# A change to a kernel

A Trainium2 kernel in raw Bass for eight cores. Each change is traced through the code before it is run; then its result is given, and at the end why.

## The inputs

From the reference program:

~~~python
D_MODEL = 1024
BATCH = 4
SEQ = 4096
DEPTH = 1
DEC_BATCH = 16
DEC_SEQ = 16
PAST_LEN = 4096
CHUNK = 64
D_MIX = D_MODEL
D_POOL = D_MIX // 2
D_CONV = D_MIX - D_POOL
POOL_WINDOWS = (2, 4, 8, 16)
N_POOL_GROUPS = len(POOL_WINDOWS)
POOL_GROUP = D_POOL // N_POOL_GROUPS
POOL_HIST = max(POOL_WINDOWS) - 1
CONV_WIDTH = 31
CONV_HIST = CONV_WIDTH - 1
D_IN = 2 * D_POOL + 3 * D_CONV
RMS_EPS = 1e-6
LN_EPS = 1e-5
kernel_name = "hymba_pool_conformer_stream"
def setup_inputs(seed: int = 0) -> dict:
    key = jax.random.key(seed)
    ks = jax.random.split(key, 16)
    f32 = jnp.float32
    nrm = lambda k, s: jax.random.normal(k, s, f32)
    return {
        'x_prompt': nrm(ks[0], (BATCH, SEQ, D_MODEL)),
        'x_sample': nrm(ks[1], (DEC_BATCH, DEC_SEQ, D_MODEL)),
        'cache_pool': nrm(ks[2], (DEPTH, DEC_BATCH, POOL_HIST, D_POOL)),
        'cache_conv': 0.5 * nrm(ks[3], (DEPTH, DEC_BATCH, CONV_HIST, D_CONV)),
        'norm_g': 1.0 + 0.05 * nrm(ks[4], (DEPTH, D_MODEL)),
        'w_in': nrm(ks[5], (DEPTH, D_MODEL, D_IN)) * D_MODEL ** -0.5,
        'pool_mix': nrm(ks[6], (DEPTH, N_POOL_GROUPS, POOL_GROUP, POOL_GROUP)) * POOL_GROUP ** -0.5,
        'pool_scale': 1.0 + 0.1 * nrm(ks[7], (DEPTH, D_POOL)),
        'dw_w': nrm(ks[8], (DEPTH, CONV_WIDTH, D_CONV)) * CONV_WIDTH ** -0.5,
        'dw_b': 0.02 * nrm(ks[9], (DEPTH, D_CONV)),
        'ln_g': 1.0 + 0.05 * nrm(ks[10], (DEPTH, D_CONV)),
        'ln_b': 0.02 * nrm(ks[11], (DEPTH, D_CONV)),
        'pw_w': nrm(ks[12], (DEPTH, D_CONV, D_CONV)) * D_CONV ** -0.5,
        'pw_b': 0.02 * nrm(ks[13], (DEPTH, D_CONV)),
        'w_out': nrm(ks[14], (DEPTH, D_MIX, D_MODEL)) * D_MIX ** -0.5,
        'final_g': 1.0 + 0.05 * nrm(ks[15], (D_MODEL,)),
    }
~~~

## The kernel

This version passes the check below. Parts that the changes do not touch are left out, as marked.

~~~python
import functools
from contextlib import ExitStack
import numpy as np
import concourse.bass as bass
import concourse.mybir as mybir
from concourse.bass_utils import run_bass_kernel_spmd
F32 = mybir.dt.float32
BF16 = mybir.dt.bfloat16
ALU = mybir.AluOpType
AF = mybir.ActivationFunctionType
class Sched:
    def __init__(self, nc):
        self.nc = nc
        self.ops = []
        self.last_w = {}
        self.readers = {}
        self.last_dma = {}
        self.cur_batch = {}
        self.batch_last = {}
        self.over = []
    def op(self, eng, fn, reads=(), writes=(), dma=None, batch=None):
        idx = len(self.ops)
        deps = set()
        for k in reads:
            if k in self.last_w:
                deps.add(self.last_w[k])
        for k in writes:
            if k in self.last_w:
                deps.add(self.last_w[k])
            deps.update(self.readers.get(k, ()))
            if k not in self.last_w:
                for new, olds in self.over:
                    if k.startswith(new):
                        for old in olds:
                            if old in self.last_w:
                                deps.add(self.last_w[old])
                            deps.update(self.readers.get(old, ()))
        same_batch = (batch is not None and self.cur_batch.get(dma) == batch)
        if dma is not None and dma in self.last_dma and not same_batch:
            deps.add(self.last_dma[dma])
        deps.discard(idx)
        self.ops.append(dict(eng=eng, fn=fn, deps=deps, dma=dma, batch=batch))
        if batch is not None:
            self.cur_batch[dma] = batch
            self.batch_last[(dma, batch)] = idx
        if dma is not None:
            self.last_dma[dma] = idx
        for k in writes:
            self.last_w[k] = idx
            self.readers[k] = set()
        for k in reads:
            self.readers.setdefault(k, set()).add(idx)
        return idx
    def emit(self, stack):
# ... lines 55 to 98 left out
        for st in cnt:
            nm = ('d_' + st[1]) if isinstance(st, tuple) else ('e_' + st)
            sems[st] = stack.enter_context(nc.semaphore(nm))
        nwait = 0
        for i, o in enumerate(ops):
# ... lines 104 to 115 left out
            if isinstance(st, tuple):
                ins.then_inc(sems[st], 16)
            elif i in signal:
                ins.then_inc(sems[st], 1)
        return dict(n_ops=len(ops), n_waits=nwait, n_signal=len(signal))
NPH = 16
NQ = 4
TAU = 128
VT = 130
UT = 129
WINS = (2, 4, 8, 16)
NTAP = 31
NG = 64
GCH = 8
NCHUNK = 8
EPS_RMS = 1e-6
EPS_LN = 1e-5
NPP = 153
NHG = 4
NXA = 8
def build_program():
    nc = bass.Bass("TRN2", target_bir_lowering=False)
    def din(name, shape):
        return nc.dram_tensor(name, list(shape), F32, kind="ExternalInput").ap()
    def dout(name, shape):
        return nc.dram_tensor(name, list(shape), F32, kind="ExternalOutput").ap()
# ... lines 142 to 152 left out
    wt_d = din("wtab", (128, NCHUNK, 384))
    pp_d = din("pp", (128, NPP))
    id_d = din("ident", (128, 128))
    yp_d = dout("yp", (2048, 1024))
    ys_d = dout("ys", (32, 1024))
    st_d = dout("states", (128, 540))
    vd_d = nc.dram_tensor("vdram", [NQ, 512, 4 * VT], BF16, kind="Internal").ap()
    base = (nc.sbuf_base + 63) // 64 * 64
    top = nc.sbuf_usable_end
    with ExitStack() as st:
        def at(off, name, shape, dt):
            n = 1
            for s_ in shape[1:]:
                n *= s_
            n *= 2 if dt == BF16 else 4
            off = (off + 31) // 32 * 32
            assert base + off + n <= top, (name, base + off + n, top)
            return nc.alloc_sbuf_tensor_at(name, list(shape), dt, offset=base + off), off + n
        o = 0
        HT, o = at(o, "HT", (128, NQ, 8, 512), BF16)
        z_win = o
        WIN, o = at(o, "WIN", (128, 20, 1024), BF16)
        WOUT, z = at(z_win, "WOUT", (128, 8, 1024), BF16)
# ... lines 176 to 180 left out
        STG = {}
# ... lines 182 to 187 left out
        MIXC = [None, None]
        MIXC[0], z = at(z_vs, "MIXC0", (128, 4, 512), BF16)
        MIXC[1], z = at(z, "MIXC1", (128, 4, 512), BF16)
        assert z <= o
        z_u = o
        U, o = at(o, "U", (128, 4, NPH, UT), F32)
        CO, z = at(z_u, "CO", (128, NPH, 512), F32)
        assert z <= o
        z_a = o
        XA = []
        for k in range(4):
            t, o = at(o, "XA%d" % k, (128, 1024), F32)
            XA.append(t)
        HG = []
        for k in range(NHG):
            t, o = at(o, "HG%d" % k, (128, 1024), BF16)
            HG.append(t)
        THH, o = at(o, "THH", (128, 4, 64), F32)
        SGPH, o = at(o, "SGPH", (128, 4, 32), F32)
        PRODS, o = at(o, "PRODS", (128, 2, 16, NTAP), F32)
        PSA, o = at(o, "PSA", (128, 2, 32), F32)
        ONE, o = at(o, "ONE", (1, 128), F32)
        PSB, o = at(o, "PSB", (128, 2, 32), F32)
        PL, z = at(z_a, "PL", (128, 4, NPH, TAU), BF16)
        z_p = z
        PA, z = at(z, "PA", (128, NPH, UT), F32)
        PB, z = at(z, "PB", (128, NPH, UT), F32)
        o = max(o, z)
        SGC = [None, None]
        SGC[0], z = at(z_p, "SGC0", (128, 4, 512), F32)
        SGC[1], z = at(z, "SGC1", (128, 4, 512), F32)
        assert z <= o
        z_v = o
        VST = [None, None]
        VST[0], o = at(o, "VST0", (128, 4, 4, VT), BF16)
        VST[1], o = at(o, "VST1", (128, 4, 4, VT), BF16)
        TH = [None, None]
        TH[0], o = at(o, "TH0", (128, 512), F32)
        TH[1], o = at(o, "TH1", (128, 512), F32)
        SGP = [None] * 4
        SGP[2], z = at(z_v, "SGP2", (128, 512), F32)
        SGP[3], z = at(z, "SGP3", (128, 512), F32)
        SGP[0], z = at(o - 4096, "SGP0", (128, 512), F32)
        SGP[1], z = at(z, "SGP1", (128, 512), F32)
        assert z <= o
        LNOT, z = at(z_v, "LNOT", (128, 4, 512), BF16)
        LNZH, z = at(z, "LNZH", (32, 512), F32)
        ST, z = at(z, "ST", (128, 540), F32)
        assert z <= o - 4096
        assert z <= o
        z_w = o
        WT = [None] * 4
        for k in range(3):
            WT[k], o = at(o, "WT%d" % k, (128, 24, 128), BF16)
        z = z_w
        for k in range(4, NXA):
            t, z = at(z, "XA%d" % k, (128, 1024), F32)
            XA.append(t)
        XR = [None] * 4
        z = z_w
        for k in range(4):
            XR[k], z = at(z, "XR%d" % k, (128, 1024), F32)
        assert z <= o
        GB, z = at(o, "GB", (128, 1024), F32)
        WT[3], o = at(o, "WT3", (128, 24, 128), BF16)
        WTAB = [None, None]
        WTAB[0], o = at(o, "WTAB0", (128, 24, 16), F32)
        WTAB[1], o = at(o, "WTAB1", (128, 24, 16), F32)
        FGB, z = at(z_win + 24576, "FGB", (128, 1024), F32)
        ID32, o = at(o, "ID32", (128, 128), F32)
        IDB, o = at(o, "IDB", (128, 128), BF16)
        PP, o = at(o, "PP", (128, NPP), F32)
        o = (o + 31) // 32 * 32
        NEGH, o = at(o, "NEGH", (128, 4), F32)
        STAT, o = at(o, "STAT", (128, 72), F32)
        BNS, o = at(o, "BNS", (128, 17, 6), F32)
        MV, o = at(o, "MV", (128, 17, 2), F32)
# ... lines 265 to 273 left out
        XH, o = at(o, "XH", (64, 1024), F32)
        HTH, o = at(o, "HTH", (128, 8, 64), BF16)
        US, o = at(o, "US", (128, 4, 2, 32), F32)
        VS32, o = at(o, "VS32", (128, 4, 2, 48), F32)
        PLS, o = at(o, "PLS", (128, 4, 32), BF16)
        PMW, o = at(o, "PMW", (128, 4, 128), BF16)
        z = 2048
        SGCH, o = at(o, "SGCH", (128, 4, 32), F32)
        COS, o = at(o, "COS", (128, 4, 32), F32)
        MIXPH, o = at(o, "MIXPH", (128, 4, 32), BF16)
        MIXCH, z = at(z, "MIXCH", (128, 4, 32), BF16)
        LNOTH, z = at(z, "LNOTH", (128, 4, 32), BF16)
        o_end = o
        PSB_ = [st.enter_context(nc.psum_tensor("PS%d" % s, [128, 512], F32)) for s in range(8)]
        PSH = [p.bitcast(BF16)[:] for p in PSB_]
        S = Sched(nc)
        k_win = ['WIN%d' % m for m in range(12)]
        k_u = ['U%dq%d' % (c, q) for c in range(4) for q in range(4)] + ['U%dh' % c for c in range(4)]
        k_a = ['XA%d' % k for k in range(NXA)] + ['HG%d' % k for k in range(NHG)] + ['PSA', 'PSB', 'PRS', 'ONE'] + \
            ['THH%d' % c for c in range(4)] + ['SGPH%d' % c for c in range(4)]
        k_v = ['VST%dc%d' % (s, c) for s in range(2) for c in range(4)] + ['VST0h', 'VST1h', 'TH0', 'TH1']
        k_w = ['WT%d_%d' % (s, j) for s in range(4) for j in range(8)]
        k_v0 = ['VST0c%d' % c for c in range(4)] + ['VST0h']
        k_v1 = ['VST1c%d' % c for c in range(4)] + ['VST1h']
        k_h0 = ['HT%d' % p for p in range(4)]
        for p in range(8, 16):
            S.over.append(('HT%d' % p, ['STG%d' % m for m in (8, 9, 10, 11)]))
        for m in (12, 16):
            S.over.append(('WIN%d' % m, ['STG%d' % i for i in (0, 4, 1, 5)]))
        for q in range(4):
            S.over.append(('VS%d' % q, ['STG%d' % i for i in (2, 6, 3, 7)]))
        for new, olds in (
                ('WOUT', k_win), ('PWW', k_win), ('DWB', k_win),
                ('MIXC', ['VS%d' % q for q in range(4)]), ('CO', k_u),
                ('PL', k_a), ('PA', k_a), ('PB', k_a), ('SGC', ['PA', 'PB']),
                ('SGP0', ['TH0']), ('SGP1', ['TH1']), ('SGP2', k_v0), ('SGP3', k_v0),
                ('LNOT', k_v0 + ['SGP2', 'SGP3']), ('LNZH', k_v0 + k_v1), ('XR', k_w),
                ('WT0_', ['XA%d' % k for k in range(4, NXA)]), ('WT1_', ['XA%d' % k for k in range(4, NXA)]),
                ('WT2_', ['XA%d' % k for k in range(4, NXA)]), ('WT3_', ['GB']), ('STO', k_v1),
                ('FGB', ['WIN12']),
                ('JUNKB', k_h0),
                ('MIXCH', k_h0), ('THLNO', k_h0), ('T16', [])):
            S.over.append((new, olds))
        held = set()
        cnt = dict(ps=0, hg=0, th=0, sgp=0, lt=0)
        def psum():
            while cnt['ps'] % 8 in held:
                cnt['ps'] += 1
            i = cnt['ps'] % 8
            cnt['ps'] += 1
            return i, 'PS%d' % i
        def r3(ap, a):
            return ap.rearrange("p (a b) -> p a b", a=a)
        def load(dst, src, key, chan, eng='sp', extra=()):
            S.op(eng, lambda e: e.dma_start(out=dst, in_=src), writes=[key] + list(extra), dma=chan)
        def act(out, in_, func, reads, writes, **kw):
            S.op('act', lambda e: e.activation(out=out, in_=in_, func=func, **kw), reads=reads, writes=writes)
        def tt(out, a, b, op, reads, writes, eng='dve'):
            S.op(eng, lambda e: e.tensor_tensor(out=out, in0=a, in1=b, op=op), reads=reads, writes=writes)
        def ts(out, a, s1, op0, reads, writes, s2=None, op1=None, eng='dve'):
            if op1 is None:
                S.op(eng, lambda e: e.tensor_scalar(out=out, in0=a, scalar1=s1, scalar2=None, op0=op0),
                     reads=reads, writes=writes)
            else:
                S.op(eng, lambda e: e.tensor_scalar(out=out, in0=a, scalar1=s1, scalar2=s2, op0=op0, op1=op1),
                     reads=reads, writes=writes)
        def stt(out, a, s, b, op0, op1, reads, writes):
            S.op('dve', lambda e: e.scalar_tensor_tensor(out=out, in0=a, scalar=s, in1=b, op0=op0, op1=op1),
                 reads=reads, writes=writes)
        def mm(out, lhsT, rhs, start, stop, reads, writes):
            S.op('pe', lambda e: e.matmul(out, lhsT=lhsT, rhs=rhs, start=start, stop=stop),
                 reads=reads, writes=writes)
        def tr(out, in_, ident, reads, writes):
            S.op('pe', lambda e: e.transpose(out=out, in_=in_, identity=ident), reads=reads, writes=writes)
        MU, MVB, MVA, MGP, MGC = 8, 0, 4, 12, 16
        wkey = {}
        def load_win(lo, hi, chan):
            for m in range(lo, hi):
                wkey[m] = 'WIN%d' % lo
            S.op('pool', lambda e: e.dma_start(out=WIN[:, lo:hi, :],
                                               in_=win_d[:, lo:hi].rearrange("p m k c -> p m (k c)")),
                 writes=['WIN%d' % lo], dma=chan)
        def stage_win(m, eng):
            load(STG[m][:], win_d[:, m].rearrange("p k c -> p (k c)"), 'STG%d' % m, 'w%d' % m, eng)
        def cast_win(m, eng):
            wkey[m] = 'WIN%d' % m
            S.op(eng, lambda e: e.tensor_copy(out=WIN[:, m, :], in_=STG[m][:]), reads=['STG%d' % m],
                 writes=['WIN%d' % m])
        def wk(m, k):
            return WIN[:, m, k * 128:(k + 1) * 128]
        xt_d = xp_d.rearrange("(t p) d -> p t d", p=NPH)
        def load_x(p, eng='sp'):
            s = p % NXA
            load(XA[s][:], xt_d[p], 'XA%d' % s, 'xa%d' % s, eng)
# ... lines 368 to 375 left out
        def stat(i, kind):
            c = i * 4 + kind
            return STAT[:, c:c + 1], 'ST%d' % c
        def rms(i, xt, xk, a, npart, junk, junkk):
            ss, ssk = stat(i, a)
            rs, rsk = stat(i, a + 1)
            S.op('act', lambda e: e.activation(out=junk, in_=xt, func=AF.Square, scale=1.0 / 32.0,
                                               accum_out=ss[0:npart, :]),
                 reads=[xk, 'STAT'], writes=[ssk, junkk])
            ts(ss[0:npart, :], ss[0:npart, :], EPS_RMS, ALU.add, [ssk], [ssk])
            tt(rs[0:npart, :], ss[0:npart, :], NEGH[0:npart, 0:1], ALU.pow, [ssk, 'NEGH', 'STAT'], [rsk], eng='pool')
            return rs, rsk
        def pre(p):
            n = 64 if p == 'h' else 128
            i = 16 if p == 'h' else p
            xt = XH[0:64, :] if p == 'h' else XA[p % NXA][:]
            xk = 'XH' if p == 'h' else 'XA%d' % (p % NXA)
            h = cnt['hg'] % NHG
            cnt['hg'] += 1
            rs, rsk = rms(i, xt, xk, 0, n, HG[h][0:n, :], 'HG%d' % h)
            hg_of[p] = h
            stt(HG[h][0:n, :], xt, rs[0:n, :], GB[0:n, :], ALU.mult, ALU.mult, [xk, rsk, 'GB'], ['HG%d' % h])
        def trans(p):
            n = 64 if p == 'h' else 128
            h = hg_of[p]
            b, bk = psum()
            for k in range(8):
                tr(PSH[b][:, k * n:(k + 1) * n], HG[h][0:n, k * 128:(k + 1) * 128], IDB[0:n, 0:n],
                   ['HG%d' % h, 'IDB'], [bk])
            if p == 'h':
                act(HTH[:], r3(PSH[b][:, 0:512], 8), AF.Copy, [bk], ['HTH'])
            else:
                q, pq = p // 4, p % 4
                act(HT[:, q, :, pq * 128:(pq + 1) * 128], r3(PSH[b], 8), AF.Copy, [bk], ['HT%d' % p])
        def proj(q, m):
# ... lines 411 to 419 left out
            return PSB_[b], bk
        def u_unit(q, c):
            acc, bk = proj(q, MU + c)
            if q == 'h':
                act(US[:, c, :, 16:32], r3(acc[:, 0:32], 2), AF.Copy, [bk], ['USn%d' % c])
                act(U[:, c, :, 0:1], acc[:, 32:64].rearrange("p (a b) -> p a b", b=2)[:, :, 1:2], AF.Copy,
                    [bk], ['U%dh' % c])
            else:
                act(U[:, c, 4 * q:4 * q + 4, 1:UT], r3(acc[:], 4), AF.Copy, [bk], ['U%dq%d' % (c, q)])
        def u_tiles(q):
            bs = [psum() for _ in range(4)]
            held.update(b for b, _ in bs)
            def tile(j, cs=(0, 1, 2, 3)):
                for c in cs:
                    for k in range(8):
                        mm(PSB_[bs[c][0]][:, j * 128:(j + 1) * 128], wk(MU + c, k),
                           HT[:, q, k, j * 128:(j + 1) * 128], k == 0, k == 7, [wkey[MU + c], 'HT%d' % (4 * q + j)],
                           [bs[c][1]])
            def out():
                for c in range(4):
                    act(U[:, c, 4 * q:4 * q + 4, 1:UT], r3(PSB_[bs[c][0]][:], 4), AF.Copy, [bs[c][1]],
                        ['U%dq%d' % (c, q)])
                    held.discard(bs[c][0])
            return tile, out
        def v_unit(q, c):
            acc, bk = proj(q, MVB + c)
            if q == 'h':
                act(THH[:, c, :], acc[:, 0:64], AF.Tanh, [bk], ['THH%d' % c], scale=0.5)
                acc2, bk2 = proj(q, MVA + c)
                stt(VS32[:, c, :, 32:48], r3(THH[:, c, 0:32], 2), 1.0, r3(acc2[:, 0:32], 2), ALU.add, ALU.mult,
                    [bk2, 'THH%d' % c], ['VSn%d' % c])
                stt(VH[:, c, :, :], THH[:, c, 32:64].rearrange("p (a b) -> p a b", b=2), 1.0,
                    acc2[:, 32:64].rearrange("p (a b) -> p a b", b=2), ALU.add, ALU.mult,
                    [bk2, 'THH%d' % c], ['VH%d' % c])
                return
            t = cnt['th'] % 2
            cnt['th'] += 1
            act(TH[t][:], acc[:], AF.Tanh, [bk], ['TH%d' % t], scale=0.5)
            acc2, bk2 = proj(q, MVA + c)
            s = q % 2
            th3, ac3 = r3(TH[t][:], 4), r3(acc2[:], 4)
            stt(VST[s][:, c, :, 2:VT], th3, 1.0, ac3, ALU.add, ALU.mult, [bk2, 'TH%d' % t], ['VST%dc%d' % (s, c)])
            v32 = V32T[:, c, :].rearrange("p (t a) -> p a t", t=2)[:, 4 * q:4 * q + 4, :]
            stt(v32, th3[:, :, 126:128], 1.0, ac3[:, :, 126:128], ALU.add, ALU.mult,
                [bk2, 'TH%d' % t], ['V32T%d_%d' % (q, c)])
        def v_halo(q):
            s = q % 2
            S.op('pool', lambda e: e.tensor_copy(out=VST[s][:, :, :, 0:2], in_=VH[:, :, 4 * q:4 * q + 4, :]),
                 reads=['VH%d' % c for c in range(4)], writes=['VST%dh' % s])
        def v_shuffle(q):
            s = q % 2
            S.op('sp', lambda e: e.dma_start(
                out=vd_d[q].rearrange("(c p) x -> p c x", p=128), in_=VST[s][:].rearrange("p c a x -> p c (a x)")),
                reads=['VST%dc%d' % (s, c) for c in range(4)] + ['VST%dh' % s], writes=['VD%d' % q], dma='vw%d' % s)
            S.op('sp', lambda e: e.dma_start(
                out=VS[32 * q:32 * q + 32, :, :],
                in_=vd_d[q].rearrange("(g j) (a x) -> (j a) g x", j=8, a=4)),
                reads=['VD%d' % q], writes=['VS%d' % q], dma='vr%d' % s)
        def add(out, a, b, rd, wr):
            tt(out, a, b, ALU.add, rd, wr)
        def pool_init():
            for t, k in ((PA, 'PA'), (PB, 'PB')):
                S.op('dve', lambda e, t=t: e.memset(t[:, :, 0:1], 0.0), writes=[k])
        def pool_group(c):
            uk = ['U%dq%d' % (c, q) for q in range(4)] + ['U%dh' % c]
            u3 = U[:, c]
            bufs = [(PA[:], 'PA'), (PB[:], 'PB')]
            items = []
            src, sk = u3, uk
            k = 1
            def level(dst, dk, src, sk, k):
                add(dst[:, k:16, :], src[:, k:16, :], src[:, 0:16 - k, :], sk, [dk])
                add(dst[:, 0:k, 1:UT], src[:, 0:k, 1:UT], src[:, 16 - k:16, 0:TAU], sk, [dk])
            def last(src, sk):
                stt(PL[:, c, :, :], src[:, :, 1:UT], 1.0 / WINS[c], u3[:, :, 1:UT], ALU.mult, ALU.subtract,
                    sk + uk, ['PL%d' % c])
                tt(T16[:], src[:, :, 1:2].rearrange("p a b -> p (a b)"), INV[:, c, :], ALU.mult,
                   sk + ['INV%d' % c], ['T16'])
                tt(PL[:, c, :, 0:1].rearrange("p a b -> p (a b)"), T16[:],
                   u3[:, :, 1:2].rearrange("p a b -> p (a b)"), ALU.subtract, ['T16'] + uk, ['PL%d' % c])
            n = 0
            while k < WINS[c]:
                dst, dk = bufs[n % 2]
                n += 1
                items.append(functools.partial(level, dst, dk, src, sk, k))
                src, sk = dst, [dk]
                k *= 2
            items.append(functools.partial(last, src, sk))
            return items
        def pool_sample():
            for m, w in enumerate(WINS):
                uk = ['USn%d' % m, 'USh%d' % m]
                us = US[:, m]
                src, sk = us, uk
                bufs = [(PSA, 'PSA'), (PSB, 'PSB')]
                k = 1
                n = 0
                lo = 16 - (w - 1)
                while k < w:
                    dst, dk = bufs[n % 2]
                    n += 1
                    lo += k
                    add(dst[:, :, lo:32], src[:, :, lo:32], src[:, :, lo - k:32 - k], sk, [dk])
                    src, sk = dst, [dk]
                    k *= 2
                assert lo == 16
                stt(r3(PLS[:, m, :], 2), src[:, :, 16:32], 1.0 / w, us[:, :, 16:32], ALU.mult, ALU.subtract,
                    sk + uk, ['PLS%d' % m])
        def gp_unit(q, c):
            acc, bk = proj(q, MGP + c)
            b, pk = psum()
            if q == 'h':
                act(SGPH[:, c, :], acc[:, 0:32], AF.Silu, [bk], ['SGPH%d' % c])
                mm(PSB_[b][:, 0:32], PMW[:, c, :], PLS[:, c, :], True, True, ['PMW', 'PLS%d' % c], [pk])
                stt(MIXPH[:, c, :], PSB_[b][:, 0:32], PP[:, c:c + 1], SGPH[:, c, :], ALU.mult, ALU.mult,
                    [pk, 'PP', 'SGPH%d' % c], ['MIXPH%d' % c])
                return
            s = cnt['sgp'] % 4
            cnt['sgp'] += 1
            act(SGP[s][:], acc[:], AF.Silu, [bk], ['SGP%d' % s])
            plq = PL[:, c, 4 * q:4 * q + 4, :].rearrange("p a b -> p (a b)")
            mm(PSB_[b][:], PMW[:, c, :], plq, True, True, ['PMW', 'PL%d' % c], [pk])
            stt(plq, PSB_[b][:], PP[:, c:c + 1], SGP[s][:], ALU.mult, ALU.mult,
                [pk, 'PP', 'SGP%d' % s], ['MIXP%d_%d' % (q, c)])
        def load_wt(ch):
            load(WTAB[ch % 2][:].rearrange("p a b -> p (a b)"), wt_d[:, ch, :], 'WTAB%d' % (ch % 2),
                 'wtab%d' % (ch % 2))
        def build_wt(ch, js=range(8)):
            s = ch % 4
            for j in js:
                act(WT[s][:, :, j * 16:(j + 1) * 16], WTAB[ch % 2][:], AF.Copy, ['PP', 'WTAB%d' % (ch % 2)],
                    ['WT%d_%d' % (s, j)], scale=PP[:, 13 + j:14 + j])
            if 7 in js and ch + 2 < NCHUNK:
                load_wt(ch + 2)
        vsk = ['VS%d' % q for q in range(4)]
        def conv_chunk(ch):
            s = ch % 4
            for hf in range(2):
                b, bk = psum()
                for gl in range(4):
                    g = ch * 8 + hf * 4 + gl
                    for bb in range(3):
                        mm(PSB_[b][:, gl * 128:(gl + 1) * 128], VS[:, g, 2 - bb:2 - bb + 128],
                           WT[s][:, (hf * 4 + gl) * 3 + bb, :], bb == 0, bb == 2,
                           vsk + ['WT%d_%d' % (s, j) for j in range(8)], [bk])
                c0 = (ch * 8 + hf * 4) * 8
                tt(CO[:, :, c0:c0 + 32], PSB_[b][:].rearrange("p (c t) -> p t c", t=16),
                   DWB[:, c0:c0 + 32].unsqueeze(1).to_broadcast([128, 16, 32]),
                   ALU.add, [bk, 'DWB'], ['CO%d_%d' % (ch, hf)])
        cok = ['CO%d_%d' % (ch, hf) for ch in range(8) for hf in range(2)]
        def conv_sample(cs):
            for c in cs:
                dw = PP[:, 21 + 31 * c:21 + 31 * c + 31]
                for s in range(2):
                    row = VS32[:, c, s, 2:33]
                    win = bass.AP(row.tensor, row.offset, [list(row.ap[0]), [1, 16], [1, NTAP]])
                    tt(PRODS[:, s], win, dw.unsqueeze(1).to_broadcast([128, 16, NTAP]), ALU.mult,
                       ['VSn%d' % c, 'VSh%d' % c, 'PP'], ['PRS'])
                S.op('dve', lambda e, c=c: e.tensor_reduce(
                    out=COS[:, c, :], in_=PRODS[:].rearrange("p s t k -> p (s t) k"),
                    axis=mybir.AxisListType.X, op=ALU.add),
                    reads=['PRS'], writes=['CS%d' % c])
                ts(COS[:, c, :], COS[:, c, :], 0.5, ALU.mult, ['CS%d' % c, 'PP'], ['CS%d' % c],
                   s2=PP[:, 4 + c:5 + c], op1=ALU.add)
# ... lines 584 to 591 left out
        def ln_rs(i, w, n, mk, rk, nk):
# ... lines 593 to 595 left out
            stt(nm, MV[0:n, i:i + w, 0:1].rearrange("p a b -> p (a b)"), -1.0, rs, ALU.mult, ALU.mult, [mk, rk], [nk])
        def ln_apply_p(q, pq):
            p = 4 * q + pq
            act(CO[:, p, :], CO[:, p, :], AF.Identity, cok + ['RLN%d' % q, 'NMR%d' % q], ['CZ%d' % p],
                scale=RLN[:, p:p + 1], bias=NMR[:, p:p + 1])
        def ln_apply(q):
            for pq in range(4):
                ln_apply_p(q, pq)
# ... lines 604 to 629 left out
        def pw(q):
# ... lines 631 to 633 left out
            for m in range(4):
# ... lines 635 to 640 left out
                stt(dst, PSB_[b][:, 0:n], PP[:, 8 + m:9 + m], sg, ALU.add, ALU.mult,
                    [bk, 'PP', ('SGCH_%d' % m if q == 'h' else 'SGC%s_%d' % (s, m))], [('MIXCH_%d' % m if q == 'h' else 'MIXC%s_%d' % (s, m))] )
        def gc_unit(q, m):
            acc, bk = proj(q, MGC + m)
            if q == 'h':
                act(SGCH[:, m, :], acc[:, 0:32], AF.Silu, [bk], ['SGCH_%d' % m])
            else:
                act(SGC[q % 2][:, m, :], acc[:], AF.Silu, [bk], ['SGC%d_%d' % (q % 2, m)])
        def load_xr(p):
            s = p % 4
            load(XR[s][:], xt_d[p], 'XR%d' % s, 'xr%d' % s, 'sp')
        def out_mm(p, nh):
            b, bk = psum()
            n = 32 if p == 'h' else 128
            for e_ in range(8):
                if p == 'h':
                    lh = MIXPH[:, e_, :] if e_ < 4 else MIXCH[:, e_ - 4, :]
                    lk = 'MIXPH%d' % e_ if e_ < 4 else 'MIXCH_%d' % (e_ - 4)
                else:
                    q, pq = p // 4, p % 4
                    if e_ < 4:
                        lh, lk = PL[:, e_, p, :], 'MIXP%d_%d' % (q, e_)
                    else:
                        lh, lk = MIXC[q % 2][:, e_ - 4, pq * 128:(pq + 1) * 128], 'MIXC%d_%d' % (q % 2, e_ - 4)
                mm(PSB_[b][0:n, :], lh, WOUT[:, e_, nh * 512:(nh + 1) * 512], e_ == 0, e_ == 7, [lk, 'WOUT'], [bk])
            xr, xk = (XH[0:32, :], 'XH') if p == 'h' else (XR[p % 4][:], 'XR%d' % (p % 4))
            tt(xr[:, nh * 512:(nh + 1) * 512], PSB_[b][0:n, :], xr[:, nh * 512:(nh + 1) * 512], ALU.add,
               [bk, xk], [xk])
        def fin(p):
            n = 32 if p == 'h' else 128
            i = 16 if p == 'h' else p
            xr, xk = (XH[0:32, :], 'XH') if p == 'h' else (XR[p % 4][:], 'XR%d' % (p % 4))
            return rms(i, xr, xk, 2, n, JUNKB[0:n, :], 'JUNKB')
        def fin2(p, rs, rsk):
            n = 32 if p == 'h' else 128
            xr, xk = (XH[0:32, :], 'XH') if p == 'h' else (XR[p % 4][:], 'XR%d' % (p % 4))
            stt(xr, xr, rs[0:n, :], FGB[0:n, :], ALU.mult, ALU.mult, [xk, rsk, 'FGB'], [xk])
            if p == 'h':
                S.op('sp', lambda e: e.dma_start(out=ys_d, in_=xr), reads=[xk], writes=['o_ys'], dma='st_s')
            else:
                S.op('sp', lambda e: e.dma_start(
                    out=yp_d.rearrange("(t p) d -> p t d", p=NPH)[p], in_=xr),
                    reads=[xk], writes=['o_yp%d' % p], dma='st%d' % (p % 4))
        def cache_in():
            load(US[:].rearrange("p c s t -> p (c s t)"), cpool_d, 'USh0', 'c_sta', 'sp',
                 ['USh%d' % c for c in range(1, 4)] + ['USn%d' % c for c in range(4)])
            load(VS32[:].rearrange("p c s t -> p (c s t)"), cconv_d, 'VSh0', 'c_stb', 'sp',
                 ['VSh%d' % c for c in range(1, 4)] + ['VSn%d' % c for c in range(4)])
            vh = ['VSh%d' % c for c in range(4)]
            ts(VS32[:], VS32[:], 2.0, ALU.mult, vh, vh + ['VSn%d' % c for c in range(4)], eng='pool')
        def state_out():
            def put(a, shape, src, scale, reads, key):
                n = 1
                for s_ in shape:
                    n *= s_
                dst = ST[:, a:a + n]
                dst = dst.rearrange("p (c t) -> p c t", c=4) if len(shape) == 2 else \
                    dst.rearrange("p (c s t) -> p c s t", c=4, s=2)
                if scale is None:
                    S.op('pool', lambda e: e.tensor_copy(out=dst, in_=src), reads=reads, writes=[key])
                else:
                    ts(dst, src, scale, ALU.mult, reads, [key], eng='pool')
            put(60, (4, 2, 15), US[:, :, :, 17:32], None, ['USn%d' % c for c in range(4)], 'STO1')
            put(300, (4, 2, 30), VS32[:, :, :, 18:48], 0.5,
                ['VSn%d' % c for c in range(4)] + ['VSh%d' % c for c in range(4)], 'STO3')
            put(0, (4, 15), U[:, :, 1:16, TAU:UT].rearrange("p c a b -> p c (a b)"), None,
                ['U%dq%d' % (c, q) for c in range(4) for q in range(4)], 'STO0')
            put(180, (4, 30), V32T[:, :, 2:32], 0.5, ['V32T%d_%d' % (q, c) for c in range(4) for q in range(4)], 'STO2')
            S.op('sp', lambda e: e.dma_start(out=st_d, in_=ST[:]), reads=['STO%d' % i for i in range(4)],
                 writes=['o_st'], dma='st_a')
        JUNKB = at(0, "JUNKB", (128, 1024), BF16)[0]
        S.op('pool', lambda e: e.memset(NEGH[:], -0.5), writes=['NEGH'])
        S.op('pool', lambda e: e.memset(STAT[:], 0.0), writes=['STAT'])
        S.op('pool', lambda e: e.iota(IOT[:], [[1, 16]], base=0, channel_multiplier=0,
                                      allow_small_or_imprecise_dtypes=True), writes=['IOT'])
        load(XH[0:1, :], ng_d, 'GROW', 'c_gb')
        load_x(0)
        load(ID32[:], id_d, 'ID32', 'c_id', 'act')
        stage_win(8, 'sp')
        stage_win(9, 'sp')
        load_x(1)
        stage_win(10, 'sp')
        stage_win(11, 'sp')
        load_x(2)
        load_x(3)
        for m in (0, 4, 1, 5, 2, 6):
            stage_win(m, 'sp')
        load_x(4)
        load_x(5)
        stage_win(3, 'sp')
        stage_win(7, 'sp')
        load_x(6)
        load_x(7)
        S.op('dve', lambda e: e.tensor_copy(out=IDB[:], in_=ID32[:]), reads=['ID32'], writes=['IDB'])
        gain()
        utile, uout = u_tiles(0)
        pre(0)
        cast_win(8, 'dve')
        cast_win(9, 'dve')
# ... lines 740 to 744 left out
        trans(1)
        pre(2)
        utile(0, (2, 3))
        trans(2)
        pre(3)
        utile(1)
        trans(3)
        utile(2)
        utile(3)
        uout()
        load_x(8)
        load_x(9)
        load(XH[:], xh_d, 'XH', 'c_xh', 'sp', ['GROW'])
        load_x(10)
        load_x(11)
        S.op('sp', lambda e: e.dma_start(out=PP[:], in_=pp_d), writes=['PP'], dma='c_pp')
        for m in (0, 4, 1, 5, 2, 6):
            cast_win(m, 'pool')
        v_unit(0, 0)
        v_unit(0, 1)
        pre(4)
        v_unit(0, 2)
        pre(5)
        cast_win(3, 'pool')
        cast_win(7, 'pool')
        utile, uout = u_tiles(1)
        trans(4)
        utile(0)
        trans(5)
        utile(1)
        pre(6)
        v_unit(0, 3)
        pre(7)
        trans(6)
        utile(2)
        trans(7)
        utile(3)
        uout()
        cache_in()
        for p in range(12, 16):
            load_x(p)
        pre(8)
        v_unit(1, 0)
        pre(9)
        v_unit(1, 1)
        pre('h')
        trans(8)
        pre(10)
        v_unit(1, 2)
        trans(9)
        trans('h')
        pre(11)
        v_unit('h', 0)
        v_unit('h', 1)
        v_unit(1, 3)
        v_unit('h', 2)
        v_unit('h', 3)
        v_halo(0)
        v_shuffle(0)
        v_halo(1)
        v_shuffle(1)
        S.op('pool', lambda e: e.dma_start(out=PMW[:], in_=pmw_d), writes=['PMW'], dma='wpm')
        load_win(12, 16, 'wgp')
        load_win(16, 20, 'wgc')
        trans(10)
        pre(12)
        trans(11)
        pre(13)
        u_unit(2, 0)
        u_unit(2, 1)
        trans(12)
        pre(14)
        u_unit(2, 2)
        trans(13)
        pre(15)
        u_unit(2, 3)
        for c in range(4):
            u_unit('h', c)
        load_wt(0)
        load_wt(1)
        trans(14)
        trans(15)
        pool_sample()
        ts(CNT[:], IOT[:], PP[:, 12:13], ALU.add, ['IOT', 'PP'], ['CNT'], s2=1.0, op1=ALU.add)
        for m, w in enumerate(WINS):
            ts(INV[:, m, :], CNT[:], float(w), ALU.min, ['CNT'], ['INV%d' % m])
            S.op('dve', lambda e, m=m: e.reciprocal(out=INV[:, m, :], in_=INV[:, m, :]),
                 reads=['INV%d' % m], writes=['INV%d' % m])
        conv_sample((0, 1))
        for c in (3, 2, 1, 0):
            u_unit(3, c)
            if c < 2:
                for i in (c, c + 2):
                    gp_unit('h', i)
                    gc_unit('h', i)
        conv_sample((2, 3))
        pool_init()
        pg = iter([x for c in (3, 2, 1, 0) for x in pool_group(c)])
        def pooling(n):
            for _ in range(n):
                f = next(pg, None)
                if f is not None:
                    f()
        pooling(1)
        v_halo(2)
        for c in range(4):
            v_unit(2, c)
            build_wt(c // 2, range(4 * (c % 2), 4 * (c % 2) + 4))
            pooling(1)
        v_shuffle(2)
        v_halo(3)
        for c in range(4):
            v_unit(3, c)
            build_wt(2 + c // 2, range(4 * (c % 2), 4 * (c % 2) + 4))
            pooling(1)
        v_shuffle(3)
        state_out()
        load(DWB[:], rows_d[0:1, :].partition_broadcast(128), 'DWB', 'c_sta')
        for q in range(4):
            gp_unit(q, 3)
            pooling(1)
        for q in range(4):
            gp_unit(q, 2)
            pooling(1)
        pooling(20)
        S.op('pool', lambda e: e.dma_start(out=PWW[:], in_=pww_d), reads=['VS3'], writes=['PWW'], dma='wpm')
        S.op('pool', lambda e: e.dma_start(out=WOUT[:], in_=wout_d), reads=['VS3'], writes=['WOUT'], dma='wgp')
        ch = 0
        for c in (1, 0):
            for q in range(4):
                conv_chunk(ch)
                gp_unit(q, c)
                if ch + 4 < NCHUNK:
                    build_wt(ch + 4)
                ch += 1
        load(FGB[:], fg_d.partition_broadcast(128), 'FGB', 'c_stb')
        for p in range(4):
            load_xr(p)
        ln_stats(0)
        for m in range(4):
            gc_unit(0, m)
        ln_apply(0)
        ln_h()
        ln_stats(1)
        for m in range(3):
            gc_unit(1, m)
        lno_trans(0)
        gc_unit(1, 3)
        pw(0)
        ln_apply_p(1, 0)
        ln_apply_p(1, 1)
        ln_apply_p(1, 2)
        pend = None
        def fin_pend():
            fin2(*pend)
            if pend[0] != 'h' and pend[0] + 4 < NPH:
                load_xr(pend[0] + 4)
        for q in range(4):
            for pq in range(4):
                p = 4 * q + pq
                out_mm(p, 0)
                if pend is not None:
                    fin_pend()
                out_mm(p, 1)
                pend = (p,) + fin(p)
                if q < 2:
                    gc_unit(q + 2, pq)
                if p == 1:
                    lno_trans_h()
                if p == 2:
                    pw('h')
                if pq == 1 and q < 3:
                    lno_trans(q + 1)
                if pq == 2 and q < 3:
                    pw(q + 1)
                if q < 3 and pq == 0:
                    ln_apply_p(q + 1, 3)
                if q < 2 and pq == 1:
                    ln_stats(q + 2)
                if q < 2 and pq >= 2:
                    ln_apply_p(q + 2, pq - 2)
                if q < 2 and pq == 3:
                    ln_apply_p(q + 2, 2)
            if q == 1:
                out_mm('h', 0)
                fin_pend()
                out_mm('h', 1)
                pend = ('h',) + fin('h')
        fin_pend()
        outs = ['o_ys', 'o_st']
        outs += ['o_yp%d' % p for p in range(NPH)]
        S.op('sp', None, reads=outs)
        info = S.emit(st)
        info['sbuf'] = base + o_end
        info['top'] = top
    return nc, info
_CACHE = {}
def _get_program():
    if 'nc' not in _CACHE:
        _CACHE['nc'], _CACHE['info'] = build_program()
    return _CACHE['nc']
def _pack_pp(inp, pos0):
    pp = np.zeros((128, NPP), np.float32)
    def col4(v):
        return np.ascontiguousarray(np.asarray(v, np.float32).reshape(4, 128).T)
    pp[:, 0:4] = col4(inp['pool_scale'][0])
    pp[:, 4:8] = col4(inp['dw_b'][0])
# ... lines 952 to 957 left out
    pp[:, 149:153] = col4(inp['ln_b'][0])
    pp[:, 21:145] = dw.T.reshape(4, 128, NTAP).transpose(1, 0, 2).reshape(128, 4 * NTAP)
    return pp
def _wtab(dw):
# ... lines 962 to 970 left out
    ch = 8 * g[None, :] + j[:, None]
# ... lines 972 to 978 left out
def _rows(a, *dims):
    return a.reshape((128, 4) + dims).transpose(2, 3, 1, 0).reshape(dims + (512,))
# ... lines 981 to 998 left out
        wtab=_wtab(inp['dw_w'][0]),
# ... lines 1000 to 1010 left out
        m.update(xp=xp, xh=xh,
                 cpool=_channels(cpool[2 * c:2 * c + 2], 32, 1),
                 cconv=_channels(cconv[2 * c:2 * c + 2], 48, 2),
                 pp=_pack_pp(inp, float(s * 2048)))
# ... lines 1015 to 1027 left out
        st = np.asarray(r[c]['states'])
# ... lines 1029 to 1035 left out
~~~

## The check

Each version is built for the chip and then run in the instruction-level simulator with its race detector on. The run must end, and the outputs must be finite and agree with the reference within bounds. A version can fail by a data race, a semaphore race, a deadlock, NaN or inf, wrong values, a read of memory that it has not written, or a refusal by the build. The simulator fills memory that was never written with NaN and refuses most reads of bytes that still belong to an earlier tile.

## Change 1, to the kernel above

~~~diff
--- before.py
+++ after.py
@@ -203,8 +203,6 @@
             t, o = at(o, "HG%d" % k, (128, 1024), BF16)
             HG.append(t)
         THH, o = at(o, "THH", (128, 4, 64), F32)
-        SGPH, o = at(o, "SGPH", (128, 4, 32), F32)
-        PRODS, o = at(o, "PRODS", (128, 2, 16, NTAP), F32)
         PSA, o = at(o, "PSA", (128, 2, 32), F32)
         ONE, o = at(o, "ONE", (1, 128), F32)
         PSB, o = at(o, "PSB", (128, 2, 32), F32)
@@ -232,7 +230,7 @@
         assert z <= o
         LNOT, z = at(z_v, "LNOT", (128, 4, 512), BF16)
         LNZH, z = at(z, "LNZH", (32, 512), F32)
-        ST, z = at(z, "ST", (128, 540), F32)
+        ST, z = at(max(z, z_v + 6144), "ST", (128, 540), F32)
         assert z <= o - 4096
         assert z <= o
         z_w = o
@@ -249,10 +247,13 @@
             XR[k], z = at(z, "XR%d" % k, (128, 1024), F32)
         assert z <= o
         GB, z = at(o, "GB", (128, 1024), F32)
+        z = o
         WT[3], o = at(o, "WT3", (128, 24, 128), BF16)
-        WTAB = [None, None]
-        WTAB[0], o = at(o, "WTAB0", (128, 24, 16), F32)
-        WTAB[1], o = at(o, "WTAB1", (128, 24, 16), F32)
+        PRODS, z = at(z, "PRODS", (128, 2, 16, NTAP), F32)
+        WTAB = [None] * 4
+        for k in range(3):
+            WTAB[k], o = at(o, "WTAB%d" % k, (128, 24, 16), F32)
+        WTAB[3], z = at(z_v + 4160, "WTAB3", (128, 24, 16), F32)
         FGB, z = at(z_win + 24576, "FGB", (128, 1024), F32)
         ID32, o = at(o, "ID32", (128, 128), F32)
         IDB, o = at(o, "IDB", (128, 128), BF16)
@@ -280,6 +281,7 @@
         z = 2048
         SGCH, o = at(o, "SGCH", (128, 4, 32), F32)
         COS, o = at(o, "COS", (128, 4, 32), F32)
+        SGPH, o = at(o, "SGPH", (128, 4, 32), F32)
         MIXPH, o = at(o, "MIXPH", (128, 4, 32), BF16)
         MIXCH, z = at(z, "MIXCH", (128, 4, 32), BF16)
         LNOTH, z = at(z, "LNOTH", (128, 4, 32), BF16)
@@ -289,8 +291,8 @@
         S = Sched(nc)
         k_win = ['WIN%d' % m for m in range(12)]
         k_u = ['U%dq%d' % (c, q) for c in range(4) for q in range(4)] + ['U%dh' % c for c in range(4)]
-        k_a = ['XA%d' % k for k in range(NXA)] + ['HG%d' % k for k in range(NHG)] + ['PSA', 'PSB', 'PRS', 'ONE'] + \
-            ['THH%d' % c for c in range(4)] + ['SGPH%d' % c for c in range(4)]
+        k_a = ['XA%d' % k for k in range(NXA)] + ['HG%d' % k for k in range(NHG)] + ['PSA', 'PSB', 'ONE'] + \
+            ['THH%d' % c for c in range(4)]
         k_v = ['VST%dc%d' % (s, c) for s in range(2) for c in range(4)] + ['VST0h', 'VST1h', 'TH0', 'TH1']
         k_w = ['WT%d_%d' % (s, j) for s in range(4) for j in range(8)]
         k_v0 = ['VST0c%d' % c for c in range(4)] + ['VST0h']
@@ -307,10 +309,10 @@
                 ('MIXC', ['VS%d' % q for q in range(4)]), ('CO', k_u),
                 ('PL', k_a), ('PA', k_a), ('PB', k_a), ('SGC', ['PA', 'PB']),
                 ('SGP0', ['TH0']), ('SGP1', ['TH1']), ('SGP2', k_v0), ('SGP3', k_v0),
-                ('LNOT', k_v0 + ['SGP2', 'SGP3']), ('LNZH', k_v0 + k_v1), ('XR', k_w),
+                ('LNOT', k_v0 + ['SGP2', 'SGP3']), ('WTAB3', k_v1), ('LNZH', k_v0 + k_v1 + ['WTAB3']), ('XR', k_w),
                 ('WT0_', ['XA%d' % k for k in range(4, NXA)]), ('WT1_', ['XA%d' % k for k in range(4, NXA)]),
-                ('WT2_', ['XA%d' % k for k in range(4, NXA)]), ('WT3_', ['GB']), ('STO', k_v1),
-                ('FGB', ['WIN12']),
+                ('WT2_', ['XA%d' % k for k in range(4, NXA)]), ('WT3_', ['GB', 'PRS']), ('PRS', ['GB']), ('STO', k_v1),
+                ('FGB', ['WIN12']), ('XF', ['HT%d' % p for p in range(16)]),
                 ('JUNKB', k_h0),
                 ('MIXCH', k_h0), ('THLNO', k_h0), ('T16', [])):
             S.over.append((new, olds))
@@ -541,16 +543,15 @@
             mm(PSB_[b][:], PMW[:, c, :], plq, True, True, ['PMW', 'PL%d' % c], [pk])
             stt(plq, PSB_[b][:], PP[:, c:c + 1], SGP[s][:], ALU.mult, ALU.mult,
                 [pk, 'PP', 'SGP%d' % s], ['MIXP%d_%d' % (q, c)])
+        wslot = (0, 1, 2, 0, 1, 2, 3, 0)
         def load_wt(ch):
-            load(WTAB[ch % 2][:].rearrange("p a b -> p (a b)"), wt_d[:, ch, :], 'WTAB%d' % (ch % 2),
-                 'wtab%d' % (ch % 2))
+            i = wslot[ch]
+            load(WTAB[i][:].rearrange("p a b -> p (a b)"), wt_d[:, ch, :], 'WTAB%d' % i, 'wtab%d' % i)
         def build_wt(ch, js=range(8)):
-            s = ch % 4
+            s, i = ch % 4, wslot[ch]
             for j in js:
-                act(WT[s][:, :, j * 16:(j + 1) * 16], WTAB[ch % 2][:], AF.Copy, ['PP', 'WTAB%d' % (ch % 2)],
+                act(WT[s][:, :, j * 16:(j + 1) * 16], WTAB[i][:], AF.Copy, ['PP', 'WTAB%d' % i],
                     ['WT%d_%d' % (s, j)], scale=PP[:, 13 + j:14 + j])
-            if 7 in js and ch + 2 < NCHUNK:
-                load_wt(ch + 2)
         vsk = ['VS%d' % q for q in range(4)]
         def conv_chunk(ch):
             s = ch % 4
@@ -671,6 +672,66 @@
             i = 16 if p == 'h' else p
             xr, xk = (XH[0:32, :], 'XH') if p == 'h' else (XR[p % 4][:], 'XR%d' % (p % 4))
             return rms(i, xr, xk, 2, n, JUNKB[0:n, :], 'JUNKB')
+        def last_two():
+            def part(p, i, lo, n):
+                q, pq = p // 4, p % 4
+                b, bk = psum()
+                for e_ in range(8):
+                    if e_ < 4:
+                        lh, lk = PL[:, e_, p, :], 'MIXP%d_%d' % (q, e_)
+                    else:
+                        lh, lk = MIXC[q % 2][:, e_ - 4, pq * 128:(pq + 1) * 128], 'MIXC%d_%d' % (q % 2, e_ - 4)
+                    mm(PSB_[b][:, 0:n], lh, WOUT[:, e_, lo:lo + n], e_ == 0, e_ == 7, [lk, 'WOUT'], [bk])
+                return b, bk
+            def add_sq(p, i, lo, n, b, bk, sc):
+                xr, xk = XR[p % 4], 'XR%d' % (p % 4)
+                sl = slice(lo, lo + n)
+                pk = '%s_%d' % (xk, i)
+                tt(xr[:, sl], PSB_[b][:, 0:n], xr[:, sl], ALU.add, [bk, xk], [pk])
+                ss, ssk = STAT[:, sc + i:sc + i + 1], 'SSL%d' % (sc + i)
+                S.op('act', lambda e: e.activation(
+                    out=JUNKB[:, sl], in_=xr[:, sl], func=AF.Square, scale=1.0 / 32.0, accum_out=ss),
+                    reads=[pk, 'STAT'], writes=[ssk, 'JUNKB'])
+            def root(sc, n, rc):
+                a = STAT[:, sc:sc + 1]
+                stt(a, a, EPS_RMS, STAT[:, sc + 1:sc + 2], ALU.add, ALU.add,
+                    ['SSL%d' % sc, 'SSL%d' % (sc + 1)], ['SSL%d' % sc])
+                return a
+            def pw_(sc, rc):
+                tt(STAT[:, rc:rc + 1], STAT[:, sc:sc + 1], NEGH[:, 0:1], ALU.pow,
+                   ['SSL%d' % sc, 'NEGH', 'STAT'], ['RSL%d' % rc], eng='pool')
+                return STAT[:, rc:rc + 1], 'RSL%d' % rc
+            p, l = NPH - 2, NPH - 1
+            out = yp_d.rearrange("(t p) d -> p t d", p=NPH)
+            x14, x15 = XR[p % 4], XR[l % 4]
+            k14 = ['XR%d_%d' % (p % 4, i) for i in range(2)]
+            k15 = ['XR%d_%d' % (l % 4, i) for i in range(3)]
+            a = part(p, 0, 0, 512)
+            add_sq(p, 0, 0, 512, *a, 58)
+            fin_pend()
+            a = part(p, 1, 512, 512)
+            add_sq(p, 1, 512, 512, *a, 58)
+            a = part(l, 0, 0, 512)
+            root(58, 2, 62)
+            r14, r14k = pw_(58, 62)
+            add_sq(l, 0, 0, 512, *a, 68)
+            a = part(l, 1, 512, 256)
+            add_sq(l, 1, 512, 256, *a, 68)
+            a = part(l, 2, 768, 256)
+            add_sq(l, 2, 768, 256, *a, 68)
+            tt(XF[:], x15[:, 0:512], FGB[:, 0:512], ALU.mult, [k15[0], 'FGB'], ['XF'])
+            root(68, 2, 66)
+            tt(STAT[:, 68:69], STAT[:, 68:69], STAT[:, 70:71], ALU.add, ['SSL68', 'SSL70'], ['SSL68'])
+            r15, r15k = pw_(68, 66)
+            stt(x14[:], x14[:], r14, FGB[:], ALU.mult, ALU.mult, k14 + [r14k, 'FGB'], k14)
+            S.op('sp', lambda e: e.dma_start(out=out[p], in_=x14[:]), reads=k14, writes=['o_yp%d' % p], dma='st%d' % (p % 4))
+            act(x15[:, 0:512], XF[:], AF.Copy, ['XF', r15k], k15[:1], scale=r15)
+            stt(x15[:, 512:1024], x15[:, 512:1024], r15, FGB[:, 512:1024], ALU.mult, ALU.mult,
+                k15[1:] + [r15k, 'FGB'], k15[1:])
+            S.op('act', lambda e: e.dma_start(out=out[l][:, 0:512], in_=x15[:, 0:512]), reads=k15[:1],
+                 writes=['o_yl0'], dma='stl0')
+            S.op('sp', lambda e: e.dma_start(out=out[l][:, 512:1024], in_=x15[:, 512:1024]), reads=k15[1:],
+                 writes=['o_yl1'], dma='stl1')
         def fin2(p, rs, rsk):
             n = 32 if p == 'h' else 128
             xr, xk = (XH[0:32, :], 'XH') if p == 'h' else (XR[p % 4][:], 'XR%d' % (p % 4))
@@ -709,6 +770,7 @@
             S.op('sp', lambda e: e.dma_start(out=st_d, in_=ST[:]), reads=['STO%d' % i for i in range(4)],
                  writes=['o_st'], dma='st_a')
         JUNKB = at(0, "JUNKB", (128, 1024), BF16)[0]
+        XF = at(8192, "XF", (128, 512), F32)[0]
         S.op('pool', lambda e: e.memset(NEGH[:], -0.5), writes=['NEGH'])
         S.op('pool', lambda e: e.memset(STAT[:], 0.0), writes=['STAT'])
         S.op('pool', lambda e: e.iota(IOT[:], [[1, 16]], base=0, channel_multiplier=0,
@@ -767,77 +829,73 @@
         pre(5)
         cast_win(3, 'pool')
         cast_win(7, 'pool')
+        trans(4)
+        trans(5)
+        v_unit(0, 3)
+        pre(6)
+        pre(7)
+        for p in range(12, 14):
+            load_x(p)
         utile, uout = u_tiles(1)
-        trans(4)
+        trans(6)
         utile(0)
-        trans(5)
         utile(1)
-        pre(6)
-        v_unit(0, 3)
-        pre(7)
-        trans(6)
+        pre(8)
+        trans(7)
+        pre(9)
+        for p in range(14, 16):
+            load_x(p)
+        cache_in()
         utile(2)
-        trans(7)
         utile(3)
         uout()
-        cache_in()
-        for p in range(12, 16):
-            load_x(p)
-        pre(8)
+        trans(8)
+        pre('h')
         v_unit(1, 0)
-        pre(9)
+        trans(9)
+        pre(10)
+        pre(11)
         v_unit(1, 1)
-        pre('h')
-        trans(8)
-        pre(10)
-        v_unit(1, 2)
-        trans(9)
         trans('h')
-        pre(11)
+        trans(10)
+        pre(12)
+        pre(13)
         v_unit('h', 0)
         v_unit('h', 1)
-        v_unit(1, 3)
-        v_unit('h', 2)
-        v_unit('h', 3)
-        v_halo(0)
-        v_shuffle(0)
-        v_halo(1)
-        v_shuffle(1)
+        trans(11)
         S.op('pool', lambda e: e.dma_start(out=PMW[:], in_=pmw_d), writes=['PMW'], dma='wpm')
         load_win(12, 16, 'wgp')
         load_win(16, 20, 'wgc')
-        trans(10)
-        pre(12)
-        trans(11)
-        pre(13)
-        u_unit(2, 0)
-        u_unit(2, 1)
-        trans(12)
         pre(14)
-        u_unit(2, 2)
-        trans(13)
-        pre(15)
-        u_unit(2, 3)
+        v_unit('h', 2)
+        v_unit('h', 3)
         for c in range(4):
             u_unit('h', c)
+        v_halo(0)
+        v_shuffle(0)
+        u_unit(2, 0)
+        trans(12)
+        u_unit(2, 1)
+        pre(15)
+        trans(13)
+        u_unit(2, 2)
         load_wt(0)
         load_wt(1)
+        load_wt(2)
         trans(14)
+        u_unit(2, 3)
         trans(15)
+        v_unit(1, 2)
         pool_sample()
         ts(CNT[:], IOT[:], PP[:, 12:13], ALU.add, ['IOT', 'PP'], ['CNT'], s2=1.0, op1=ALU.add)
         for m, w in enumerate(WINS):
             ts(INV[:, m, :], CNT[:], float(w), ALU.min, ['CNT'], ['INV%d' % m])
             S.op('dve', lambda e, m=m: e.reciprocal(out=INV[:, m, :], in_=INV[:, m, :]),
                  reads=['INV%d' % m], writes=['INV%d' % m])
-        conv_sample((0, 1))
-        for c in (3, 2, 1, 0):
-            u_unit(3, c)
-            if c < 2:
-                for i in (c, c + 2):
-                    gp_unit('h', i)
-                    gc_unit('h', i)
-        conv_sample((2, 3))
+        conv_sample((0,))
+        u_unit(3, 3)
+        u_unit(3, 2)
+        conv_sample((1,))
         pool_init()
         pg = iter([x for c in (3, 2, 1, 0) for x in pool_group(c)])
         def pooling(n):
@@ -846,11 +904,24 @@
                 if f is not None:
                     f()
         pooling(1)
+        v_unit(1, 3)
+        v_halo(1)
+        v_shuffle(1)
+        pooling(1)
+        u_unit(3, 1)
+        u_unit(3, 0)
+        pooling(1)
         v_halo(2)
         for c in range(4):
             v_unit(2, c)
+            gp_unit('h', c)
+            gc_unit('h', c)
             build_wt(c // 2, range(4 * (c % 2), 4 * (c % 2) + 4))
-            pooling(1)
+            if c % 2:
+                load_wt(3 + c // 2)
+                conv_sample((2 + c // 2,))
+            else:
+                pooling(1)
         v_shuffle(2)
         v_halo(3)
         for c in range(4):
@@ -858,6 +929,9 @@
             build_wt(2 + c // 2, range(4 * (c % 2), 4 * (c % 2) + 4))
             pooling(1)
         v_shuffle(3)
+        load_wt(5)
+        load_wt(7)
+        load_wt(6)
         state_out()
         load(DWB[:], rows_d[0:1, :].partition_broadcast(128), 'DWB', 'c_sta')
         for q in range(4):
@@ -902,6 +976,9 @@
         for q in range(4):
             for pq in range(4):
                 p = 4 * q + pq
+                if p == NPH - 2:
+                    last_two()
+                    break
                 out_mm(p, 0)
                 if pend is not None:
                     fin_pend()
@@ -930,9 +1007,8 @@
                 fin_pend()
                 out_mm('h', 1)
                 pend = ('h',) + fin('h')
-        fin_pend()
         outs = ['o_ys', 'o_st']
-        outs += ['o_yp%d' % p for p in range(NPH)]
+        outs += ['o_yl0', 'o_yl1'] + ['o_yp%d' % p for p in range(NPH - 1)]
         S.op('sp', None, reads=outs)
         info = S.emit(st)
         info['sbuf'] = base + o_end
~~~

### Trace

1. Hunks in the order of the diff:
 - SGPH and PRODS leave the `z_a` block, where PA and PB lie on top.
 - ST is placed at `max(z, z_v + 6144)`.
 - PRODS goes under WT3/GB. WTAB has four slots, slot 3 at `z_v + 4160`.
 - SGPH gets its own bytes after COS.
 - `k_a` loses PRS and SGPH. New `over` entries cover WTAB3, LNZH, WT3_, PRS and XF.
 - `wslot` names the WTAB slot of each chunk. The automatic `load_wt(ch + 2)` goes.
 - `last_two()` replaces the output of rows 14 and 15, with STAT columns 58, 59, 62, 66, 68–70 and the buffer XF at byte 8192 (in HT).
 - The middle of the program is reordered: trans, pre, v_unit, u_unit, conv_sample and pooling.
 - Explicit `load_wt` calls are placed. The tail calls `last_two()` and the list of outputs changes.

2. Sizes in the `z_a` block. XA 16384 + HG 8192 + THH 1024 + PSA 256 + ONE 512 + PSB 256 = 26624. PL 16384 + PA 8256 + PB 8256 = 32896. `o = max(o, z)` gives 32896 both before and after, since the old first sum was 31104. Every later base up to WT3 is therefore unmoved.

3. Total space. Permanent growth is one WTAB (1536) plus SGPH (512), 2048 bytes. Adding up: HT 32768, WIN to 73728, VS (if 64×130 bf16, 16640) to 90368, U to 123392, the `z_a` block to 156288, VST to 164608, TH to 168704, WT0–2 to 187136, WT3 to 193280, WTAB 4608 to 197888, ID32/IDB/PP to 199268, STAT/BNS/MV to about 200168. The left-out declarations (INV, VH, V32T and others) are not printed; at about 1.4 KiB they reach near 201600. XH, HTH, US, VS32, PLS, PMW, SGCH, COS, SGPH and MIXPH add 10752, to about 212350. The Trainium skill's SBUF page gives about 208 KiB usable, 212992. That leaves some hundreds of bytes, less `base`. The exact total cannot be formed, so a small space risk stays. A fourth permanent WTAB would have gone over, which fits with slot 3 being aliased.

4. The `z_v` block. VST0 is 0–4160, VST1 4160–8320. WTAB3 is 4160–5696. LNOT is 0–4096, LNZH 4096–6144, ST 6144–8304. `assert z <= o - 4096` compares 8304 with 8320 and holds. ST and WTAB3 do not touch. LNZH overlaps WTAB3, and `k_v0 + k_v1 + ['WTAB3']` names it.

5. Is WTAB3 loaded while VST1 is still read? `load_wt(6)` is recorded after `v_shuffle(3)`, which reads `VST1c*` and `VST1h`. At the first write of key WTAB3 the loop over `self.over` adds the last writers and readers of `k_v1`. The load depends on that DMA by its index. Closed. `build_wt(6)` comes in the conv loop at ch=2, before `ln_h()`, so it is a recorded reader when LNZH is first written (`ln_h` itself is left out).

6. WTAB slots by hand. `load_wt(0..2)` fill slots 0, 1, 2. In the q=2 loop c=0 and c=1 build chunk 0, and `load_wt(3 + c // 2)` at c=1 loads chunk 3 into slot 0. c=2 and c=3 build chunk 1, then chunk 4 goes to slot 1. In the q=3 loop chunk 2 (slot 2) and chunk 3 (slot 0) are built. Then chunks 5, 7 and 6 load slots 2, 0 and 3. The conv loop builds 4, 5, 6, 7 from slots 1, 2, 3, 0. Each chunk is loaded before its build and each overwritten slot was already used; the `WTAB%d` key orders the reload behind the ACT reads.

7. PRODS at WT3's start, 3968 bytes, under GB (4096) and WT3 (6144). Are all GB reads recorded before the first PRS write? `pre(15)` is the last GB reader and stands before `conv_sample((0,))`; `('PRS', ['GB'])` takes it. The last `conv_sample` is at c=3 of the q=2 loop; WT3 is first written at c=2 of the q=3 loop, and `('WT3_', ['GB', 'PRS'])` holds every WT3_j behind the final reduce.

8. HG slots. The pre order is 0..9, h, 10..15, so h has index 10, 10 has 11, 15 has 16. Index i needs trans of index i−4 recorded first. pre(8): trans(4) done. pre(9): trans(5). pre(h): trans(6). pre(10): trans(7). pre(11): trans(8). pre(12): trans(9). pre(13): trans(h). pre(14): trans(10). pre(15): trans(11). Each trans stands earlier in the new text, so no row is lost.

9. XA slots. `load_x(12)` and `load_x(13)` refill slots 4 and 5 after pre(4) and pre(5). `load_x(14)` and `load_x(15)` refill 6 and 7 after pre(6) and pre(7). WT0–2 first overwrite XA4–7 in the q=2 loop, after pre(15).

10. Tiles of q=1: `utile(0)` and `utile(1)` follow trans(4) and trans(5); `utile(2)` and `utile(3)` follow trans(7). Only transposes run while the four banks are in `held`, and `psum()` skips those.

11. VST and halos. v_unit('h', 0..3) precede `v_halo(0)`. `v_shuffle(0)` precedes v_unit(2, ·), which rewrites VST0. v_unit(1,2) and v_unit(1,3) are later but still ahead of `v_halo(1)`, `v_shuffle(1)` and v_unit(3, ·). `cache_in()` precedes every 'h' unit that writes USn or VSn.

12. Pooling has 5+4+3+2 = 14 items. The first, group 3 level 1, follows u_unit(3,3). Items 2 and 3 follow; items 4 and 5 fall at c=0 and c=2 of the q=2 loop, finishing PL3. The four of the q=3 loop finish group 2. So gp_unit(q,3) and gp_unit(q,2) read finished PL. `pooling(20)` takes any rest before gp_unit(q,1). gp_unit('h', ·) now runs after PA and PB are live; SGPH in its own bytes makes that safe. THH, HG, PSA and ONE have no use after `pool_init()`.

13. last_two, data. XR2 holds row 14, loaded by the `fin_pend` of row 10; XR3 holds row 15, from row 11. `tt` reads key `XR2` and writes `XR2_0`, so the load is waited for. The Square reads the piece key. `fin_pend()` inside finishes row 13, and 13+4 loads nothing. Closure names `fin_pend`, `pend` and XF are bound before the call.

14. STAT columns. 58, 59 and 62 are the fin columns of rows 14 and 15, now free. 68–70 lie within 72 and are zeroed by the memset; no printed line uses them. Column 66 is the sum of 'h': does the new pow race with it? The 'h' pow on POOL reads 66, and `fin2('h')` on DVE waits for its result; the new pow waits on later DVE writes of SSL68. Ordered through DVE. The sums are right: 58+eps+59, and 68+eps+69+70.

15. XF at 8192–10240 lies in HT of q=1; its `over` entry holds every HT reader, the last being gc_unit(3, 3). The ACT Copy writes `XR3_0` after both XF's read and the Square, by key. Three output DMAs read finished keys; `o_yl0`, `o_yl1` and `o_yp14` are all in the final read. DMA from ACT is HWDGE, legal by the DMA page of the Trainium skill. The matmuls of 256 columns each keep within one bank.

16. Weighing: no unordered pair, stale slot or missing writer was found. Every dependency points to an earlier op, so no cycle appears from the printed lines (emit is left out). The riskiest new access is WTAB3 over VST1, closed by `('WTAB3', k_v1)`. What remains is the tight SBUF total of step 3. The forecast is that the version will pass.

Verdict before the run: it passes the check (chance of passing: 85 in 100).

### Result

The version passed the check. It also gave the right result on a Trainium2 chip.

## Why change 1 passed

A near version failed with a data race:

~~~text
RaceCondition: Single-core race (core 0)
WRITE(SGPH_74) without proper synchronization with prior op READ(PB_80) which is DVE instruction #96, but this WRITE is only synchronized with DVE instructions through #64.
Prior Instruction I-1153 : DVE TensorTensor wait:S[e_dve]>=70 out=[dt.float32@PA_79_set+516:[[2064, 128], [1, 1548]]] in=[dt.float32@PB_80_set+516:[[2064, 128], [1, 1548]], dt.float32@PB_80_set:[[2064, 128], [1, 1548]]] op=AluOpType.add  update:S[e_dve]++1
Current Instruction I-1189 : ACT Activation wait:S[e_pe]>=66 out=[dt.float32@SGPH_74_set:[[128, 128], [1, 32]]] in=[dt.float32@PS1_set:[[512, 128], [1, 32]], 0, 1, 0] func=ActivationFunctionType.Silu  update:S[e_act]++1
~~~

From that version to this one:

~~~diff
--- before.py
+++ after.py
@@ -204,5 +204,4 @@
             HG.append(t)
         THH, o = at(o, "THH", (128, 4, 64), F32)
-        SGPH, o = at(o, "SGPH", (128, 4, 32), F32)
         PSA, o = at(o, "PSA", (128, 2, 32), F32)
         ONE, o = at(o, "ONE", (1, 128), F32)
@@ -283,4 +282,5 @@
         SGCH, o = at(o, "SGCH", (128, 4, 32), F32)
         COS, o = at(o, "COS", (128, 4, 32), F32)
+        SGPH, o = at(o, "SGPH", (128, 4, 32), F32)
         MIXPH, o = at(o, "MIXPH", (128, 4, 32), BF16)
         MIXCH, z = at(z, "MIXCH", (128, 4, 32), BF16)
@@ -293,5 +293,5 @@
         k_u = ['U%dq%d' % (c, q) for c in range(4) for q in range(4)] + ['U%dh' % c for c in range(4)]
         k_a = ['XA%d' % k for k in range(NXA)] + ['HG%d' % k for k in range(NHG)] + ['PSA', 'PSB', 'ONE'] + \
-            ['THH%d' % c for c in range(4)] + ['SGPH%d' % c for c in range(4)]
+            ['THH%d' % c for c in range(4)]
         k_v = ['VST%dc%d' % (s, c) for s in range(2) for c in range(4)] + ['VST0h', 'VST1h', 'TH0', 'TH1']
         k_w = ['WT%d_%d' % (s, j) for s in range(4) for j in range(8)]
@@ -893,6 +893,8 @@
             S.op('dve', lambda e, m=m: e.reciprocal(out=INV[:, m, :], in_=INV[:, m, :]),
                  reads=['INV%d' % m], writes=['INV%d' % m])
+        conv_sample((0,))
         u_unit(3, 3)
         u_unit(3, 2)
+        conv_sample((1,))
         pool_init()
         pg = iter([x for c in (3, 2, 1, 0) for x in pool_group(c)])
@@ -918,10 +920,11 @@
             if c % 2:
                 load_wt(3 + c // 2)
-            pooling(1)
+                conv_sample((2 + c // 2,))
+            else:
+                pooling(1)
         v_shuffle(2)
         v_halo(3)
         for c in range(4):
             v_unit(3, c)
-            conv_sample((c,))
             build_wt(2 + c // 2, range(4 * (c % 2), 4 * (c % 2) + 4))
             pooling(1)
~~~

The place most easily broken is SGPH. `gp_unit('h', c)` now runs in the q=2 loop, after `pool_init()` and the first three pooling items have used PA and PB. In the near version SGPH still sat at bytes 25600 to 26112 of the `z_a` block, inside PB (24640 to 32896).

`Sched.op` orders aliased buffers only through `S.over`, at the first write of the new key. `('PB', k_a)` with `SGPH%d` in `k_a` makes PB wait for SGPH accesses recorded earlier, and none existed. No entry makes SGPH wait for PB, so the ACT Silu carried only its PE wait. That is the message's pair: I-1189 writes SGPH while the DVE add I-1153, group 3's k=4 level, reads PB.

This version gives SGPH its own bytes with `SGPH, o = at(o, "SGPH", (128, 4, 32), F32)` after COS, and drops its name from `k_a`. The kernel before the change called `gp_unit('h', i)` before `pool_init()`, so there the one-way entry sufficed.

The `conv_sample` lines of that diff do not touch this pair. They remove a second fault, which the message does not report: in the near version `conv_sample((3,))` wrote PRODS after `build_wt(3, ...)` had begun WT3 on the same bytes.

The rule comes from the code and the message.

The trace in hindsight. The forecast was right. Step 12 decided it: "gp_unit('h', ·) now runs after PA and PB are live; SGPH in its own bytes makes that safe." Step 16 nevertheless named WTAB3 over VST1 as the riskiest access.

Step 9 is false: "WT0–2 first overwrite XA4–7 in the q=2 loop". That loop builds chunks 0 and 1 only; WT2, which lies on XA7, is first written in the q=3 loop. Its conclusion still holds. Step 10's "Only transposes run while the four banks are in `held`" is also false: `pre(8)`, `pre(9)`, `load_x` and `cache_in()` are recorded there too. Of the units other than `utile`, only the transposes call `psum()`, so that conclusion holds as well.

Step 3 guessed at left-out declarations, and its VS size was assumed; the build settles that the space suffices. Steps 5 and 16 touched the left-out `ln_h` and `emit`.

To carry over. When a unit is moved past the first write of a buffer that shares its bytes, check that the moved buffer has bytes of its own, or, if the other buffer is neither read nor written again after it, that the overlap list holds an entry in the new direction.
